# A change to a kernel

A Trainium2 kernel in raw Bass. Each change is traced through the code before it is run; then its result is given, and at the end why.

## The inputs

From the reference program:

~~~python
D_MODEL = 1024
BATCH = 1
SEQ = 512
DEPTH = 2
N_MEM = 256
HEAD_DIM = 64
N_MEM_HEADS = 4
MEM_WIDTH = N_MEM_HEADS * HEAD_DIM
CONV_WIDTH = D_MODEL - MEM_WIDTH
CONV_K = 3
N_Q_HEADS = CONV_WIDTH // HEAD_DIM
N_KV_HEADS = 4
GROUP = N_Q_HEADS // N_KV_HEADS
Q_WIDTH = N_Q_HEADS * HEAD_DIM
KV_WIDTH = N_KV_HEADS * HEAD_DIM
A_PROJ = 3 * CONV_WIDTH + MEM_WIDTH
B_PROJ = Q_WIDTH + MEM_WIDTH
WINDOW = 128
BLOCK = 128
REL_BUCKETS = 32
REL_MAX_DIST = 128
D_FF = ((8 * D_MODEL + 3 * 256 - 1) // (3 * 256)) * 256
N_A = DEPTH // 2
N_B = DEPTH - N_A
EPS = 1e-5
DEPTH_2 = 1
NSA_HEADS = 8
NSA_KV_GROUPS = 2
NSA_HEAD_DIM = 64
NSA_WIDTH = NSA_HEADS * NSA_HEAD_DIM
NSA_KV_WIDTH = NSA_KV_GROUPS * NSA_HEAD_DIM
CMP_LEN = 32
CMP_STRIDE = 16
CMP_HIDDEN = 256
SEL_BLOCK = 64
SEL_TOPN = 16
WINDOW_2 = 512
Q_BLOCK = 128
ROPE_THETA = 500000.0
ROPE_DIM = NSA_HEAD_DIM // 4
RET_HEADS = 4
RET_QK_DIM = 128
RET_V_DIM = 256
RET_QK_WIDTH = RET_HEADS * RET_QK_DIM
RET_CHUNK = 128
def setup_inputs(seed=0):
    out = dict(first_inputs(seed))
    for name, value in second_inputs(seed + 1).items():
        if name != "x":
            out[name + "_2"] = value
    return out
def setup_inputs(seed=0):
    import zlib
    import numpy as np
    out = dict(_drawn_inputs(seed))
    spreads = {}
    factors = {'kv_norm': 4.045,
     'b_sinks': 6.336,
     'mem_norm': 7.334,
     'b_nsa_gate_2': 8.0,
     'cmp_pe_k_2': 64.0,
     'cmp_pe_v_2': 8.0}
    for name, (base, spread) in spreads.items():
        noise = np.random.default_rng([zlib.crc32(name.encode()), seed]).standard_normal(out[name].shape)
        drawn = base * np.exp(spread * noise) if base else spread * noise
        out[name] = __import__('jax').numpy.asarray(drawn.astype(out[name].dtype))
    for name, factor in factors.items():
        out[name] = (out[name] * factor).astype(out[name].dtype)
    return out
~~~

## The kernel

This version passes the check below. Parts that the changes do not touch are left out, as marked.

~~~python
import math
import concourse.bass as bass
import numpy as np
from concourse import mybir
F32 = mybir.dt.float32
R32 = mybir.dt.float32r
BF16 = mybir.dt.bfloat16
ACT = mybir.ActivationFunctionType
ALU = mybir.AluOpType
AX = mybir.AxisListType
P = 128
S = 512
D = 1024
KT = D // P
NMEM = 256
HD = 64
FF = 2816
FT = FF // P
HALF = FT // 2
TB = S // P
CT = 6
RAW = 4
SLOT = HALF * P
SCALE = HD ** -0.5
EPS_A = 1e-5
EPS_B = 1e-6
# ... lines 27 to 32 stand in the diff
N_MEMKV = 5
N_CONV = 13
N_OUT0 = 28
# ... lines 36 to 46 left out
N_SECOND = 184
N_GATE = 194
N_RET = 195
N_ZN = 211
N_MA = 215
N_ZR = 231
N_MB = 239
N_FIN = 255
N_END = 263
# ... lines 56 to 60 left out
NCMP = 31
CLEN = 32
CSTRIDE = 16
GH = 4
# ... lines 65 to 68 left out
def out_index(n):
    return n if n <= N_DOWN0 else n - 8 if n <= N_DOWN1 else n - 16
def build(nc, a, out):
    K1 = 1024
    ROW = 2 * K1
# ... lines 74 to 78 left out
    g0 = (limit - 2 * FT * ROW) // ROW * ROW
    rest = [g0 + 2 * FT * ROW]
    def at(name, shape, dtype, offset):
        return nc.alloc_sbuf_tensor_at(name, shape, dtype, offset=offset)
    def sb(region, name, shape, dtype=F32):
        size = int(np.prod(shape[1:])) * (2 if dtype == BF16 else 4)
        t = at(name, shape, dtype, region[0])
        region[0] += (size + 31) // 32 * 32
        return t
    x = sb(main, "x", [P, KT, S])
    a_hi = sb(main, "a_hi", [P, KT, S], R32)
    a_lo = sb(main, "a_lo", [P, KT, S], R32)
    raw = sb(main, "raw", [P, RAW, SLOT])
    w_hi = sb(main, "w_hi", [P, 2, SLOT], R32)
    w_lo = sb(main, "w_lo", [P, 2, SLOT], R32)
    tmp_at = main[0]
    tmp = sb(main, "tmp", [P, 4, S])
    rstd = sb(main, "rstd", [P, S])
# ... lines 97 to 104 left out
    w2 = sb(main, "w2", [P, 2, 2, HD])
    ident = sb(main, "ident", [P, P])
    masks = sb(main, "masks", [P, 2 * P + TB * NCMP], BF16)
    vc = sb(main, "vc", [NCMP, 2, HD])
    ones = sb(lead, "ones", [P, P])
    gate_n = sb(lead, "gate_n", [P, TB, 24])
    hid = sb(lead, "hid", [P, 2, 2, 2 * NCMP])
    gains = sb(rest, "gains", [P, 8, KT])
    conv_w = sb(rest, "conv_w", [P, CT, 3])
    sinks = sb(rest, "sinks", [P, 12])
# ... lines 115 to 121 stand in the diff
    d32 = sb(rest, "d32", [P, 32])
    ssq = sb(rest, "ssq", [P, TB])
    bn6 = sb(rest, "bn6", [P, TB, 6])
    bn2 = sb(rest, "bn2", [P, 2, TB, 2])
    var = sb(rest, "var", [P, TB])
    rs = sb(rest, "rs", [P, TB])
# ... lines 128 to 163 left out
    bias = at("bias", [P, 12, 256], F32, g0 + 74 * K1)
# ... lines 165 to 172 left out
    p_n = at("p_n", [P, 2, GH, S], F32, g0 + 12 * K1)
    rope_n = at("rope_n", [P, 2, S], F32, g0 + 28 * K1)
    rot_r = at("rot_r", [P, 2, S], F32, g0 + 28 * K1)
    vs = at("vs", [P, TB, P], F32, g0 + 32 * K1)
    vw = at("vw", [P, TB, P], F32, g0 + 34 * K1)
    rope_r = at("rope_r", [P, 2, S], F32, g0 + 36 * K1)
# ... lines 179 to 184 stand in the diff
    w1 = at("w1", [P, 2, CLEN // 2, 256], F32, g0 + 56 * K1)
    qr = at("qr", [P, RH, S], F32, g0 + 56 * K1)
    kr = at("kr", [P, RH, S], F32, g0 + 64 * K1)
    vr = at("vr", [P, TB, RH * RDV], F32, g0 + 72 * K1)
    ya_hi = at("ya_hi", [P, GH, S], R32, g0)
    ya_lo = at("ya_lo", [P, GH, S], R32, g0 + 8 * K1)
# ... lines 191 to 204 left out
    ps = nc.alloc_psum_tensor("ps", [P, 8, S], F32)
    def sem(name):
        return nc.alloc_semaphore(name)
    raw_in = [sem(f"raw_in{i}") for i in range(RAW)]
# ... lines 209 to 216 left out
    w_hi_ready = sem("w_hi_ready")
    w_lo_ready = sem("w_lo_ready")
    blk_done = sem("blk_done")
    lin_read = sem("lin_read")
# ... lines 221 to 289 left out
    small2_in = sem("small2_in")
# ... lines 291 to 302 left out
    cmp_turned = sem("cmp_turned")
    cmp_hid = sem("cmp_hid")
    cmp_mm = sem("cmp_mm")
# ... lines 306 to 312 stand in the diff
    cm_step = sem("cm_step")
    cm_exp = sem("cm_exp")
    cm_probs = sem("cm_probs")
# ... lines 316 to 343 left out
    scratch = nc.dram_tensor("rel_scratch", (12, P, NREL), F32, kind="Internal").ap()
# ... lines 345 to 357 left out
    NS_FIRST, RT_FIRST = N_RET, N_ZN + 2
    def ns_unit(u):
        return u // 4, u % 4 // 2, u % 2, (u // 4 + 1) * P
# ... lines 361 to 367 stand in the diff
        ROPE[N_RET + 4 * h] = (1, qr[:, h, :])
        ROPE[N_RET + 4 * h + 1] = (1, kr[:, h, :])
    TURN = {N_SECOND + 2: vs[:], N_SECOND + 3: vw[:]}
    for f in range(2 * RH):
        TURN[N_RET + 4 * (f // 2) + 2 + f % 2] = vr[:, :, f * P:(f + 1) * P]
# ... lines 373 to 402 left out
    def bank_of(n):
        if n >= N_SECOND:
            if n < N_GATE:
                return n % 4
            return 0 if n < RT_FIRST + 6 else n % 2
        if n < N_CONV:
            return n % 6
        if n < N_QM1:
            return n % 2
        if n < N_QM1 + 4:
            return (0, 1, 6, 1)[n - N_QM1]
        return 4 if n >= N_OUT1 + 5 and n % 2 else 0
    with nc.Block() as block:
        @block.sync
        def _(sp):
            def load(n, slot, src, w):
                sp.wait_ge(w_lo_ready, n - (RAW - 1))
                sp.dma_start(raw[:, slot, 0:w], src).then_inc(raw_in[slot], 16)
            mid = KT * P // 2
            sp.dma_start(raw[:, 0, 0:mid], a["w8"][0][:, 0:mid]).then_inc(first_in, 16)
            for j in (1, 3):
                sp.dma_start(x[:, 2 * j:2 * j + 2, :], a["xT"][:, 2 * j:2 * j + 2, :]).then_inc(x_in[j], 16)
                if j == 1:
                    sp.dma_start(raw[:, 0, mid:KT * P], a["w8"][0][:, mid:KT * P]).then_inc(raw_in[0], 16)
            for n in range(1, RAW):
                sp.dma_start(raw[:, n, 0:KT * P], a["w8"][n]).then_inc(raw_in[n], 16)
            sp.dma_start(ident[:], a["ident"]).then_inc(const_in, 16)
            sp.dma_start(conv_w[:], a["conv_w"]).then_inc(const_in, 16)
            sp.dma_start(memx[:], a["memT"]).then_inc(mem_in, 16)
            sp.dma_start(onehot[:], a["onehot"]).then_inc(small_in, 16)
# ... lines 433 to 439 stand in the diff
                for j in range(RAW):
                    load(i * RAW + j, j, a["w8"][i * RAW + j], KT * P)
            with sp.Fori(0, 2 * KT // RAW, 1) as i:
                for j in range(RAW):
                    load(i * RAW + (N_DOWN0 + j), j, a["w_down"][i * RAW + j], SLOT)
# ... lines 445 to 450 left out
            with sp.Fori(0, (N_DOWN1 - N_FFN1) // RAW, 1) as i:
                for j in range(RAW):
                    load(i * RAW + (N_FFN1 + j), j, a["w8"][i * RAW + (N_DOWN0 + N_OUT1 - N_QM1 + j)], KT * P)
            with sp.Fori(0, 2 * KT // RAW, 1) as i:
                for j in range(RAW):
                    load(i * RAW + (N_DOWN1 + j), j, a["w_down"][i * RAW + (2 * KT + j)], SLOT)
            for n in range(N_SECOND, N_GATE):
# ... lines 458 to 467 stand in the diff
                         KT * P)
            with sp.Fori(0, (N_ZR - N_MA) // RAW, 1) as i:
                for j in (0, 2):
                    load(i * RAW + (N_MA + j), (N_MA + j) % RAW, a["w8b"][i * 2 + (B_MA + j // 2)], KT * P)
                    load(i * RAW + (N_MA + j + 1), (N_MA + j + 1) % RAW, a["w_nsa_o"][i * 2 + j // 2], GH * P)
            with sp.Fori(0, (N_END - N_ZR) // RAW, 1) as i:
                for j in range(RAW):
                    load(i * RAW + (N_ZR + j), (N_ZR + j) % RAW, a["w8b"][i * RAW + (B_MA + KT + j)], KT * P)
            sp.wait_ge(zl_ready, GH + KT)
            sp.dma_start(g_post[:], a["norm_post"].partition_broadcast(P)).then_inc(post_in, 16)
            for b in (1, 0, 2, 3):
                if b == 0:
                    sp.wait_ge(out_pool, 1)
                else:
                    sp.wait_ge(out_dve, b)
                sp.dma_start(out[b * P:(b + 1) * P, :], o_t[:, b, :]).then_inc(out_done, 16)
            sp.wait_ge(out_done, 16 * TB)
        @block.gpsimd
        def _(pool):
            pool.memset(ones[:], 1.0).then_inc(ones_ready, 1)
# ... lines 488 to 539 left out
            for i, n in enumerate(m for t in range(N_SECOND, N_END) for m in handled(t) if m in ROPE):
                kind, dst = ROPE[n]
                pool.wait_ge(rope_in, 16 * 2)
                pool.wait_ge(lin_read, out_index(n) + 1)
# ... lines 544 to 548 left out
                pool.tensor_tensor(dst, dst, turned, ALU.add).then_inc(rope_ready, 1)
# ... lines 550 to 566 left out
        def _(act):
# ... lines 568 to 571 left out
            def split(n, w, slot=None, raw_slot=None, count=None):
                slot = n % 2 if slot is None else slot
                raw_slot = n % RAW if raw_slot is None else raw_slot
                act.wait_ge(raw_in[raw_slot], 16 * (n // RAW + 1) if count is None else count)
                if not isinstance(n, int) or n >= 2:
                    act.wait_ge(blk_done, n - 1)
                act.activation(w_hi[:, slot, 0:w], raw[:, raw_slot, 0:w], ACT.Copy)\
                    .then_inc(w_hi_ready, 1)
            def square(v, k, slot, src, cols=S, first=False):
# ... lines 581 to 585 left out
                act.activation(sq[:, slot, 0:cols], src, ACT.Square).then_inc(sq_ready, 1)
# ... lines 587 to 589 left out
            def spread(v, dst, cols=S):
                act.wait_ge(norm_spread, v + 1)
                act.activation(dst, ps[:, stat_bank, 0:cols], ACT.Copy).then_inc(rstd_ready, 1)
            def residual(k, q, v, g, slot, first=False):
                act.wait_ge(lin_read, q + 1)
# ... lines 595 to 621 left out
            def mem_out(layer, t):
                act.wait_ge(mem_pv, 2 * layer + t + 1)
                dst = ym_hi[:, t, :] if layer else y_hi[:, CT + t, :]
# ... lines 625 to 653 left out
            for n in range(N_QM0, N_OUT0 + 1):
# ... lines 655 to 668 left out
                if n == 4:
                    act.wait_ge(table_mm, 1)
                    act.activation(table[:], ps[0:12, 6, 0:NREL], ACT.Copy, scale=-1.0).then_inc(table_ready, 1)
                    act.wait_ge(small_in, 16 * 4)
                    act.activation(sinks[:], sinks[:], ACT.Copy, scale=-1.0).then_inc(sinks_ready, 1)
# ... lines 674 to 690 left out
            def ffn(layer, n0, v, q0, r0):
                def body(i, first=False, last=False):
                    for j in range(2):
# ... lines 694 to 703 left out
                        act.wait_ge(lin_read, q + 1)
                        act.activation(tmp[:, 2 * j, :], tmp[:, 2 * j, :], ACT.Silu).then_inc(silu_ready, 1)
# ... lines 706 to 708 left out
                        act.activation(g_hi[:, m, :], tmp[:, 2 * j + 1, :], ACT.Copy).then_inc(g_hi_ready, 1)
# ... lines 710 to 731 left out
            act.wait_ge(lin_read, out_index(N_QM1))
            act.wait_ge(table_out, 16)
            rows = bass.AP(tensor=scratch.tensor, offset=scratch.offset + P - 1,
                           ap=[[NREL - 1, P], [P * NREL, 12], [1, 256]])
            act.dma_start(bias[:], rows).then_inc(bias_in, 16)
# ... lines 737 to 754 left out
            def sw_out(u):
                hp, b, _, _ = sw_unit(u)
                act.wait_ge(sw_pv, u + 1)
                act.activation(y_hi[:, GROUP * hp:GROUP * hp + GROUP, b * P:(b + 1) * P],
                               ps[:, 1, 0:GROUP * P].rearrange("p (g t) -> p g t", g=GROUP),
                               ACT.Copy).then_inc(ys_hi_ready, 1)
# ... lines 761 to 786 left out
            act.wait_ge(lin_read, out_index(N_SECOND))
            act.dma_start(rope_n[:], a["rope"][0]).then_inc(rope_in, 16)
            act.dma_start(rope_r[:], a["rope"][1]).then_inc(rope_in, 16)
            def ns_exps(u):
                b, jp, br, keys = ns_unit(u)
                act.wait_ge(ns_max, u + 1)
                if u >= 2:
                    act.wait_ge(ns_turned, GH * (u - 1))
                for j in range(GH):
                    act.activation(p_n[:, u % 2, j, 0:keys], ps[:, 2 + j, 0:keys], ACT.Exp,
                                   bias=nmx[:, u % 2, j:j + 1], accum_out=den[:, u % 2, j:j + 1])\
                        .then_inc(ns_exp, 1)
            def ns_normalise(u):
                keys = ns_unit(u)[3]
                act.wait_ge(ns_den, 2 * u + 2)
                act.wait_ge(ns_exp, GH * u + GH)
# ... lines 803 to 805 left out
            def ns_evac(u, js):
# ... lines 807 to 809 left out
                for j in js:
                    act.wait_ge(ns_turned, GH * u + j + 1)
# ... lines 812 to 814 left out
            def ns_out(u):
                b, jp, br, keys = ns_unit(u)
                if jp and br:
                    act.wait_ge(ns_pv, u + 1)
                    act.activation(oa[:, :, b * P:(b + 1) * P],
                                   ps[:, 1, :].rearrange("p (j t) -> p j t", j=GH), ACT.Copy)\
                        .then_inc(oa_ready, 1)
# ... lines 822 to 827 stand in the diff
                act.activation(tmp[:, e % 4, :], tmp[:, e % 4, :], func).then_inc(gated, 1)
            def rounded(i, src, dst):
                act.wait_ge(prod_ready, i + 1)
                act.activation(dst, src, ACT.Copy).then_inc(zh_ready, 1)
# ... lines 832 to 850 left out
            for n in range(N_SECOND, N_END):
# ... lines 852 to 854 left out
                    ns_evac(n - 1 - NS_FIRST, (1,))
                if NS_FIRST + 2 <= n <= NS_FIRST + NS:
                    ns_out(n - 2 - NS_FIRST)
# ... lines 858 to 864 stand in the diff
                if NS_FIRST < n <= NS_FIRST + NS:
                    ns_evac(n - 1 - NS_FIRST, (2, 3))
                if n == NS_FIRST + NS:
                    ns_out(NS - 1)
                if n == N_SECOND + 3:
                    spread(V_LAST, rstd[:])
                if n == N_SECOND + 4:
                    spread(V_PRE, acc2[:])
                if n == N_SECOND + 8:
                    act.wait_ge(cmp_hidden, 1)
                    for i in range(2):
                        rows = slice(HD * i, HD * i + 2 * NCMP)
# ... lines 877 to 886 stand in the diff
                    act.wait_ge(cm_step, 5)
                    act.activation(p_c[:], p_c[:], ACT.Exp).then_inc(cm_exp, 1)
                if NS_FIRST < n < NS_FIRST + NS:
                    ns_normalise(n - NS_FIRST)
                if n == RT_FIRST - 1:
                    act.wait_ge(ns_turned, GH * NS)
# ... lines 893 to 895 left out
            for b in range(TB):
                act.wait_ge(fin_done, b + 1)
                act.wait_ge(zl_ready, GH + 2 * KT)
# ... lines 899 to 901 left out
        def _(dve):
            def split(n, w, slot=None, raw_slot=None):
                slot = n % 2 if slot is None else slot
                raw_slot = n % RAW if raw_slot is None else raw_slot
                dve.wait_ge(w_hi_ready, n + 1)
                dve.tensor_tensor(w_lo[:, slot, 0:w], raw[:, raw_slot, 0:w],
                                  w_hi[:, slot, 0:w].bitcast(F32), ALU.subtract).then_inc(w_lo_ready, 1)
# ... lines 909 to 913 left out
            def variance(v, eps, tiles=TB):
                dve.wait_ge(norm_sum, v + 1)
                dve.tensor_scalar(var[:, 0:tiles], ps[:, stat_bank, 0:tiles], 1.0 / D, eps,
                                  ALU.mult, ALU.add).then_inc(norm_var, 1)
# ... lines 918 to 923 left out
            def scaled(n, bank, dst, factor=None):
                dve.wait_ge(blk_done, n + 1)
# ... lines 926 to 929 left out
                ins.then_inc(lin_read, 1)
            def memory_scaled(n, bank, dst):
                dve.wait_ge(blk_done, n + 1)
                dve.tensor_tensor(dst, ps[:, bank, 0:NMEM], rmem[:], ALU.mult).then_inc(lin_read, 1)
            def residual(k, n, bank):
                dve.wait_ge(blk_done, n + 1)
                dve.tensor_tensor(x[:, k, :], x[:, k, :], ps[:, bank, :], ALU.add).then_inc(lin_read, 1)
# ... lines 937 to 942 left out
            def mem_normalise(layer, t, r):
# ... lines 944 to 947 left out
                dve.tensor_tensor(pm[:, r], pm[:, r], den[:, r, :].unsqueeze(2).to_broadcast([P, TB, NMEM]),
                                  ALU.mult).then_inc(mem_probs, 1)
# ... lines 950 to 962 left out
            dve.tensor_tensor(w_lo[:, 0, 0:mid], raw[:, 0, 0:mid], w_hi[:, 0, 0:mid].bitcast(F32),
                              ALU.subtract).then_inc(first_lo, 1)
            for k in range(KT):
                operand(k, G_MIX0, k + 1)
                if k == 1:
                    dve.wait_ge(w_hi_ready, 1)
                    dve.tensor_tensor(w_lo[:, 0, mid:KT * P], raw[:, 0, mid:KT * P],
                                      w_hi[:, 0, mid:KT * P].bitcast(F32), ALU.subtract)\
                        .then_inc(w_lo_ready, 1)
                if k == 5:
                    split(1, KT * P)
            def l0_epilogue(n):
# ... lines 975 to 992 left out
                elif what == 1:
                    scaled(n, bank, v_s[:])
                    dve.wait_ge(lin_read, n + 1)
                    dve.tensor_tensor(v_s[:], v_s[:], u_s[:], ALU.mult).then_inc(conv_step, 1)
# ... lines 997 to 999 left out
                    for back in (1, 2):
                        dve.wait_ge(conv_step, 5 * i + 1 + back)
                        dve.scalar_tensor_tensor(y_s[:, back:S], v_s[:, 0:S - back],
                                                 conv_w[:, i, 2 - back:3 - back], y_s[:, back:S],
                                                 ALU.mult, ALU.add).then_inc(conv_step, 1)
                else:
                    scaled(n, bank, u_s[:])
                    dve.wait_ge(lin_read, n + 1)
                    dve.tensor_tensor(y_s[:], y_s[:], u_s[:], ALU.mult).then_inc(conv_step, 1)
# ... lines 1009 to 1011 left out
            def mv_evac(t):
                dve.wait_ge(mv_turned, t + 1)
                dst = (mv0, mv1)[t // 2][:, :, t % 2 * P:(t % 2 + 1) * P]
# ... lines 1015 to 1065 left out
            def ffn(layer, n0, v, q0):
                def body(i, first=False, last=False):
                    for j in range(2):
# ... lines 1069 to 1083 left out
                        dve.wait_ge(lin_read, q + 2)
                        dve.tensor_tensor(tmp[:, 2 * j + 1, :], tmp[:, 2 * j, :], tmp[:, 2 * j + 1, :],
                                          ALU.mult).then_inc(gu_ready, 1)
# ... lines 1087 to 1149 left out
            def sw_out(u):
                hp, b, _, _ = sw_unit(u)
                dve.wait_ge(ys_hi_ready, u + 1)
                dve.tensor_tensor(y_lo[:, GROUP * hp:GROUP * hp + GROUP, b * P:(b + 1) * P],
                                  ps[:, 1, 0:GROUP * P].rearrange("p (g t) -> p g t", g=GROUP),
                                  y_hi[:, GROUP * hp:GROUP * hp + GROUP, b * P:(b + 1) * P].bitcast(F32),
                                  ALU.subtract).then_inc(ys_lo_ready, 1)
# ... lines 1157 to 1216 left out
            def rotate(n):
                kind, i = ROPE[n][0], turned_before(n)[0]
                dve.wait_ge(rope_in, 16 * 2)
                if kind:
                    dve.wait_ge(lin_read, out_index(n) + 1)
                    first = sum(ROPE[m][0] == 0 for m in ROPES)
                    dve.wait_ge(rope_ready, max(first, i - 1))
                    src, sin, dst = strip_of(n), rope_r[:, 1, :], rot_r[:, i % 2, :]
                    dve.tensor_tensor(dst[0:HD], src[HD:P], sin[HD:P], ALU.mult)
                    dve.tensor_tensor(dst[HD:P], src[0:HD], sin[0:HD], ALU.mult).then_inc(rope_sin, 1)
                    return
                dve.wait_ge(lin_read, out_index(n) + 1)
                if i >= 2:
                    dve.wait_ge(rope_ready, i - 1)
                dst = t2[:, i % 2, :]
# ... lines 1232 to 1237 stand in the diff
                    .then_inc(turn_ready, 1)
            def windows_of(i, g, odd):
                if i == 0:
# ... lines 1241 to 1247 stand in the diff
                    ls = slice(CSTRIDE // 2 * w, CSTRIDE // 2 * (w + 1))
                    place = pe2[of, i, odd, ls].unsqueeze(2).to_broadcast([HD, CSTRIDE // 2, NCMP])
                    dve.tensor_tensor(windows[i][to, ls, g * NCMP:(g + 1) * NCMP],
                                      src[:, :, w:w + NCMP, odd], place, ALU.add).then_inc(windows_ready, 1)
# ... lines 1252 to 1265 left out
            def cmp_normalise():
# ... lines 1267 to 1274 left out
                dve.wait_ge(gate_ready, 1)
                w = d32[:].rearrange("p (b j g) -> p b j g", b=TB, j=GH)
                gates = gate_n[:].rearrange("p b (g j r) -> p b j g r", g=2, j=GH)[:, :, :, :, 0]
                dve.tensor_tensor(w, w, gates, ALU.mult).then_inc(cm_probs, 1)
# ... lines 1279 to 1286 left out
            def ns_normalise(u):
                b, jp, br, keys = ns_unit(u)
                dve.wait_ge(ns_exp, GH * u + GH)
                dve.reciprocal(den[:, u % 2, :], den[:, u % 2, :]).then_inc(ns_den, 1)
                dve.wait_ge(ns_den, 2 * u + 1)
                dve.wait_ge(gate_ready, 1)
# ... lines 1293 to 1300 left out
            def ns_evac(u):
# ... lines 1302 to 1304 left out
                dve.wait_ge(ns_turned, GH * u + 1)
# ... lines 1306 to 1333 left out
            def ret_norm(h):
# ... lines 1335 to 1337 left out
                for ic in range(TB):
                    dve.tensor_scalar(on[:, ic, :], ret_bank(ic), bn2[:, h % 2, ic, 0:1],
                                      bn2[:, h % 2, ic, 1:2], ALU.subtract, ALU.mult).then_inc(rt_norm, 1)
# ... lines 1341 to 1343 left out
            def left_over(i, src, hi, lo):
                dve.wait_ge(zh_ready, i + 1)
                dve.tensor_tensor(lo, src, hi.bitcast(F32), ALU.subtract).then_inc(zl_ready, 1)
            def epilogue(n):
                bank, q = bank_of(n), out_index(n)
                e = gated_index(n)
                t = tmp[:, e % 4, :]
                if n == N_SECOND + 1:
# ... lines 1352 to 1358 stand in the diff
                    before = n - 4 if n < N_RET else n - 2
                    if before in ROPE and (n < N_RET or before >= N_RET):
                        dve.wait_ge(rope_ready, read_of(before)[0])
                    if before in TURN and (n < N_RET or before >= N_RET):
                        dve.wait_ge(turn_ready, read_of(before)[1])
                    if n in (N_RET, N_RET + 1):
# ... lines 1365 to 1367 left out
                elif n < N_MA or N_ZR <= n < N_MB:
# ... lines 1369 to 1377 left out
                    dve.tensor_tensor(t, t, o, ALU.mult).then_inc(prod_ready, 1)
                    left_over(k, t, hi[:, i, :], lo[:, i, :])
                elif n < N_ZR:
# ... lines 1381 to 1383 left out
                    else:
                        dve.wait_ge(blk_done, n + 1)
                        dve.wait_ge(gated, e + 1)
                        dve.tensor_tensor(merged[:, i, :], t, ps[:, bank, :], ALU.mult).then_inc(lin_read, 1)
                elif n < N_FIN:
# ... lines 1389 to 1391 left out
                    else:
                        dve.wait_ge(blk_done, n + 1)
                        dve.wait_ge(gated, e + 1)
                        dve.tensor_tensor(t, t, ps[:, bank, :], ALU.mult).then_inc(lin_read, 1)
                        dve.wait_ge(lin_read, q + 1)
                        dve.tensor_tensor(t, t, merged[:, i, :], ALU.add).then_inc(prod_ready, 1)
                        left_over(12 + i, t, mg_hi[:, i, :], mg_lo[:, i, :])
            for n in range(N_SECOND, N_END):
                if n == N_SECOND + 3:
                    dve.wait_ge(rstd_ready, V_LAST + 1)
# ... lines 1402 to 1410 stand in the diff
                if NS_FIRST < n <= NS_FIRST + NS:
# ... lines 1412 to 1418 stand in the diff
                if n == NS_FIRST:
                    cmp_maxima()
                if NS_FIRST < n <= NS_FIRST + NS:
# ... lines 1422 to 1425 left out
                if n == N_SECOND + 2:
                    dve.wait_ge(norm_sum, V_PRE + 1)
                    dve.wait_ge(norm_pow, V_LAST + 1)
                    dve.tensor_tensor(rs3[:], rs[:], rs[:], ALU.mult).then_inc(pre_step, 1)
# ... lines 1430 to 1433 left out
                    dve.tensor_scalar(var[:], rs3[:], 1.0 / D, EPS_B, ALU.mult, ALU.add).then_inc(norm_var, 1)
                    dve.wait_ge(norm_pow, V_PRE + 1)
                    dve.tensor_tensor(rs2[:], rs2[:], rs[:], ALU.mult).then_inc(pre_step, 1)
# ... lines 1437 to 1447 left out
                if N_MA + 4 <= n < N_MA + 4 + KT:
                    k = n - N_MA - 4
                    dve.wait_ge(rstd_ready, V_PRE + 1)
                    dve.scalar_tensor_tensor(x[:, k, :], x[:, k, :], gains[:, G_FINAL, k:k + 1], acc2[:],
                                             ALU.mult, ALU.mult).then_inc(x1_ready, 1)
# ... lines 1453 to 1458 left out
                if n == N_GATE:
                    dve.wait_ge(cmp_mm, 1)
                    dve.wait_ge(kc_clear, 1)
                    for g in range(2):
                        rows = slice(HD * g, HD * g + HD)
                        dve.tensor_copy(kc[rows, g * NCMP:(g + 1) * NCMP], ps[rows, 4, 256:256 + NCMP])\
                            .then_inc(cmp_ready, 1)
                    dve.tensor_copy(vc[:], ps[0:NCMP, 7, 256:256 + P].rearrange("p (g d) -> p g d", g=2))\
                        .then_inc(cmp_ready, 1)
# ... lines 1468 to 1481 left out
            def post_scale(b):
                dve.wait_ge(post_rs, b + 1)
                dve.scalar_tensor_tensor(o_t[:, b, :], ps[:, 2 * b:2 * b + 2, :].rearrange("p h f -> p (h f)"),
                                         rs[:, b:b + 1], g_post[:], ALU.mult, ALU.mult).then_inc(fin_scaled, 1)
# ... lines 1486 to 1502 left out
        def _(pe):
            def strip(n, hi, lo, bank, kt=KT, k0=0, cols=S, slot=None, start=True, stop=True,
                      ready=None, rows=P, late=None,
                      aside=None, tiles=None):
                slot = n % 2 if slot is None else slot
                if isinstance(n, int) and n == 0:
                    pe.wait_ge(first_lo, 1)
                else:
                    pe.wait_ge(w_lo_ready, n + 1)
# ... lines 1512 to 1515 left out
                for at, k in enumerate(order):
                    if late and k == late[2][0]:
                        pe.wait_ge(late[0], late[1])
                    if isinstance(n, int) and n == 0 and k == kt // 2:
                        pe.wait_ge(w_lo_ready, 1)
# ... lines 1521 to 1528 left out
                    if at == kt - 1:
                        ins.then_inc(blk_done, 1)
# ... lines 1531 to 1543 left out
            def mem_scores_of(layer, t):
# ... lines 1545 to 1549 left out
                if layer:
                    pe.wait_ge(lin_read, out_index(N_QM1 + 1) + 1)
                else:
                    pe.wait_ge(lin_read, N_CONV)
                for b in range(TB):
                    for r in range(2):
                        rows = slice(HD * r, HD * r + HD)
# ... lines 1557 to 1670 left out
            def sw_scores_of(u):
# ... lines 1672 to 1677 left out
                for g in range(GROUP):
                    for s in range(2):
                        rows = slice(HD * s, HD * s + HD)
# ... lines 1681 to 1770 left out
            def turn(n):
                pe.wait_ge(lin_read, out_index(n) + 1)
# ... lines 1773 to 1776 left out
            def bank_read(n):
                if n in ROPE:
                    pe.wait_ge(rope_ready, read_of(n)[0])
                else:
                    pe.wait_ge(turn_ready, read_of(n)[1])
# ... lines 1782 to 1812 left out
            def cmp_scores():
                pe.wait_ge(cmp_ready, 3)
                bank_read(N_SECOND + 7)
                pe.wait_ge(lin_read, out_index(N_SECOND + 9) + 1)
# ... lines 1817 to 1826 left out
            def ns_scores_of(u):
                b, jp, br, keys = ns_unit(u)
                if u:
                    pe.wait_ge(ns_exp, GH * u)
# ... lines 1831 to 1901 left out
            def x1_turn(k):
                pe.wait_ge(x1_ready, KT)
                pe.wait_ge(rt_att, TB * RH)
                if k >= 2:
                    pe.wait_ge(x1_turned, k - 1)
# ... lines 1907 to 1912 stand in the diff
                pe.wait_ge(w_lo_ready, n + 1)
                pe.wait_ge(zl_ready, GH + KT + i + 1)
                order = [(b, h) for b in ((1, 2, 3, 0) if i == 0 else range(TB)) for h in range(2)]
                for b, h in order:
                    if i == 0 and b == 0:
                        pe.wait_ge(lin_read, out_index(N_FIN - 1) + 1)
# ... lines 1919 to 1926 left out
                if i < KT - 1:
                    ins.then_inc(blk_done, 1)
# ... lines 1929 to 1945 left out
            for n in range(N_SECOND, N_END):
# ... lines 1947 to 1955 left out
                if n == N_SECOND + 1:
                    sums(V_LAST)
                    pe.wait_ge(acc2_ready, 1 + KT)
                    for c in range(TB):
                        ins = pe.matmul(ps[:, stat_bank, TB + c:TB + c + 1], acc2[:, c * P:(c + 1) * P],
                                        ones[:, 0:1], start=True, stop=True)
                    ins.then_inc(norm_sum, 1)
                if n == N_SECOND + 3:
                    spread(V_LAST)
# ... lines 1965 to 1984 stand in the diff
                    else:
                        if ns_unit(u - 1)[2]:
                            pe.wait_ge(cm_pT, u // 2)
                        for m in on_tensor(n - 1):
                            bank_read(m)
                        ns_turn(u, (0, 1))
                        if u < NS - 1:
# ... lines 1992 to 2001 stand in the diff
                if n == N_SECOND + 8:
                    hidden()
                if n == N_SECOND + 9:
                    hidden_turn()
                if n == N_GATE:
                    compressed()
                if n == RT_FIRST:
                    pe.wait_ge(ns_exp, GH * NS)
# ... lines 2010 to 2017 left out
                last = [m for m in range(N_SECOND, n) if bank_of(m) == bank_of(n)]
                if last:
                    pe.wait_ge(lin_read, out_index(last[-1]) + 1)
                if n == N_MA + 1:
                    pe.wait_ge(zl_ready, GH)
                if n == N_MB + 1:
# ... lines 2024 to 2034 stand in the diff
    return w.reshape(k // P, P, n // P, P).transpose(2, 1, 0, 3).reshape(n // P, P, -1)
LOW = [0, 1, 2, 6, 7, 8]
HIGH = [3, 4, 5, 9, 10, 11]
def head_order():
    return np.concatenate([np.arange(h * HD, (h + 1) * HD) for p in zip(LOW, HIGH) for h in p])
# ... lines 2040 to 2078 left out
def kernel(**inputs):
# ... lines 2080 to 2094 left out
    q_n, k_c, v_c, k_s, v_s, k_w, v_w, g_n, z_n, q_r, k_r, v_r, z_r, m_a, m_b = np.split(w2_in, cuts, axis=1)
# ... lines 2096 to 2099 left out
    def cmp_first(v):
        return v.reshape(CLEN // 2, 2, HD, 256).transpose(1, 2, 0, 3).reshape(P, CLEN // 2, 256)
    def cmp_places(v):
        places = v.reshape(CLEN // 2, 2, HD).transpose(2, 1, 0)
        return np.concatenate([places, places])
    arrays = {
# ... lines 2106 to 2118 stand in the diff
        "w8": np.concatenate([a_in[18:20], triple[0], mkv[0][:2], mkv[1][:2], mkv[0][2:], mkv[1][2:],
                              *triple[1:], strips(w["a_w_out"][0]), pairs(0), b_in[6:8],
                              w_kv[0:3:2], b_in[0:3], w_kv[1:4:2], b_in[3:6], pairs(1)]),
        "w_out_first": b_out[:, :, FIRST_TILES].reshape(KT, P, -1),
        "w_out_late": b_out[:, :, LATE_TILES].reshape(KT, P, -1),
        "w_down": np.concatenate([strips(w["w_down"][i]).reshape(KT, P, 2, SLOT).transpose(0, 2, 1, 3)
# ... lines 2125 to 2146 left out
~~~

## The check

Each version is built for the chip and then run in the instruction-level simulator with its race detector on. The run must end, and the outputs must be finite and agree with the reference within bounds. A version can fail by a data race, a semaphore race, a deadlock, NaN or inf, wrong values, a read of memory that it has not written, or a refusal by the build. The simulator fills memory that was never written with NaN and refuses most reads of bytes that still belong to an earlier tile. The race detector takes semaphore waits and drains, with what follows from them, as order. Queue order serves between TensorE's matmuls and transposes, except in the row-tile case below; on another engine it does not order a compute instruction's write after an earlier compute instruction's read, whatever the distance. It also counts as data races, when nothing orders them, two engines on one PSUM bank and 32-partition quadrant, reads included; two matmuls from different row tiles of one tiling mode into one bank and quadrant; and two Pool instructions in which different Q7 cores both read or both write the same 16 partitions, the cores being counted from each operand's start partition. A wait on an engine's compute instruction covers its earlier compute instructions. Most reads of SBUF or PSUM bytes last written under another tensor's name are refused, padding included.

## Change 1, to the kernel above

~~~diff
--- before.py
+++ after.py
@@ -27,6 +27,7 @@
 MASKED = -1.0e30
 GROUP = 3
 NREL = 383
+GW = 32
 (G_MEM, G_MIX0, G_FFN0, G_KV, G_MIX1, G_FFN1, G_FINAL, G_PRE) = range(8)
 N_QM0 = 0
 N_CONV0 = 2
@@ -115,7 +116,6 @@
     half = sb(rest, "half", [P, TB])
     pe2 = sb(rest, "pe2", [P, 2, 2, CLEN // 2])
     kc = sb(rest, "kc", [P, 2 * NCMP])
-    gate_b = sb(rest, "gate_b", [24, 1])
     rs2 = sb(rest, "rs2", [P, TB])
     rs3 = sb(rest, "rs3", [P, TB])
     nm32 = sb(rest, "nm32", [P, 32])
@@ -179,6 +179,8 @@
     kcr = at("kcr", [P, S], F32, g0 + 40 * K1)
     vcr = at("vcr", [P, S], F32, g0 + 42 * K1)
     oa = at("oa", [P, GH, S], F32, g0 + 40 * K1)
+    gate_rows = at("gate_rows", [2 * GW, 24], F32, g0 + 46 * K1)
+    gate_b = at("gate_b", [1, 24 * TB], F32, g0 + 47 * K1)
     hidT = at("hidT", [2 * NCMP, 2, 256], F32, g0 + 16 * K1)
     p_c = at("p_c", [P, 2, GH * 2, 2, NCMP], F32, g0 + 48 * K1)
     pT_c = at("pT_c", [NCMP, GH * P], F32, g0 + 52 * K1)
@@ -306,7 +308,7 @@
     kc_clear = sem("kc_clear")
     cmp_ready = sem("cmp_ready")
     x1_ready = sem("x1_ready")
-    gate_sig = sem("gate_sig")
+    gate_in = sem("gate_in")
     gate_mm = sem("gate_mm")
     gate_ready = sem("gate_ready")
     cm_scores = sem("cm_scores")
@@ -361,7 +363,7 @@
     def short(n):
         return N_MA <= n < N_ZR and (n - N_MA) % 2 == 1
     def width(n):
-        return 24 * KT if n == N_GATE else GH * P if N_MA <= n < N_ZR and (n - N_MA) % 2 else KT * P
+        return GW * KT if n == N_GATE else GH * P if N_MA <= n < N_ZR and (n - N_MA) % 2 else KT * P
     ROPE = {N_SECOND: (0, kcr[:]), **{N_SECOND + 4 + t: (0, qn[:, t, :]) for t in range(GH)},
             N_SECOND + 8: (0, ks[:]), N_SECOND + 9: (0, kw[:])}
     for h in range(RH):
@@ -433,7 +435,7 @@
             sp.dma_start(rb[0:32, :], a["rel_bias"]).then_inc(small_in, 16)
             sp.dma_start(rb[32:33, :], a["masked"]).then_inc(small_in, 16)
             sp.dma_start(sinks[:], a["sinks"].partition_broadcast(P)).then_inc(small_in, 16)
-            for dst, src in ((w2, "cmp_w2"), (masks, "masks"), (gate_b, "gate_b")):
+            for dst, src in ((w2, "cmp_w2"), (masks, "masks")):
                 sp.dma_start(dst[:], a[src]).then_inc(small2_in, 16)
             sp.dma_start(pe2[:], a["cmp_pe"]).then_inc(small2_in, 16)
             with sp.Fori(1, N_DOWN0 // RAW, 1) as i:
@@ -458,10 +460,12 @@
                 if n == N_SECOND + RAW:
                     sp.wait_ge(lin_read, out_index(N_SECOND))
                     sp.dma_start(w1[:, 0], a["cmp_w1"][0]).then_inc(w1k_in, 16)
+                    sp.dma_start(gate_rows[:], a["gate_rows"]).then_inc(gate_in, 16)
+                    sp.dma_start(gate_b[:], a["gate_b"]).then_inc(gate_in, 16)
                 if n == N_SECOND + RAW + 2:
                     sp.dma_start(w1[:, 1], a["cmp_w1"][1]).then_inc(w1v_in, 16)
                 load(n, n % RAW, a["w8b"][n - N_SECOND], KT * P)
-            load(N_GATE, N_GATE % RAW, a["w_gates"], 24 * KT)
+            load(N_GATE, N_GATE % RAW, a["w_gates"], GW * KT)
             with sp.Fori(0, (N_MA - N_RET) // RAW, 1) as i:
                 for j in range(RAW):
                     load(i * RAW + (N_RET + j), (N_RET + j) % RAW, a["w8b"][i * RAW + (N_GATE - N_SECOND + j)],
@@ -822,6 +826,13 @@
             def ret_evac(h):
                 act.wait_ge(rt_turned, 2 * h + 2)
                 act.activation(ob[h // 2][:, h % 2 * 2 + 1, :], ps[:, 7, :], ACT.Copy).then_inc(rt_ob1, 1)
+            def gate_split():
+                by_tile = w_hi[:, N_GATE % 2, 0:2 * GW * KT].rearrange("p (k h c) -> p k h c", k=KT, h=2)
+                act.wait_ge(raw_in[N_GATE % RAW], 16 * (N_GATE // RAW + 1))
+                act.wait_ge(blk_done, N_GATE - 1)
+                act.activation(by_tile[:, :, 0, :],
+                               raw[:, N_GATE % RAW, 0:GW * KT].rearrange("p (k c) -> p k c", k=KT), ACT.Copy)\
+                    .then_inc(w_hi_ready, 1)
             def gate_strip(n, func):
                 e = gated_index(n)
                 act.wait_ge(lin_read, out_index(n) + 1)
@@ -858,7 +869,9 @@
                 if n > N_SECOND:
                     if not short(n):
                         epilogue(n - 1)
-                    if n + 1 < N_END:
+                    if n + 1 == N_GATE:
+                        gate_split()
+                    elif n + 1 < N_END:
                         split(n + 1, width(n + 1))
                     if short(n):
                         epilogue(n - 1)
@@ -877,10 +890,9 @@
                         act.activation(hidT[:, i, :], ps[rows, 4, 0:256], ACT.Gelu_apprx_tanh)\
                             .then_inc(cmp_gelu, 1)
                 if n == N_RET:
-                    act.wait_ge(small2_in, 16 * 4)
-                    act.wait_ge(lin_read, out_index(N_GATE) + 1)
-                    act.activation(tmp[0:24, 2, :], tmp[0:24, 2, :], ACT.Sigmoid, bias=gate_b[:])\
-                        .then_inc(gate_sig, 1)
+                    act.wait_ge(gate_mm, 1)
+                    act.activation(gate_n[:], ps[:, 6, 0:24 * TB].rearrange("p (b c) -> p b c", b=TB), ACT.Sigmoid)\
+                        .then_inc(gate_ready, 1)
                 if NS_FIRST <= n < NS_FIRST + NS:
                     ns_exps(n - NS_FIRST)
                 if n == NS_FIRST:
@@ -1232,6 +1244,12 @@
                 dve.stream_shuffle(dst, strip_of(n), PARTNER).then_inc(rope_turned, 1)
                 dve.wait_ge(rope_turned, i + 1)
                 dve.tensor_tensor(dst, dst, rope_n[:, 1, :], ALU.mult).then_inc(rope_sin, 1)
+            def gate_split():
+                by_tile = w_hi[:, N_GATE % 2, 0:2 * GW * KT].rearrange("p (k h c) -> p k h c", k=KT, h=2)
+                dve.wait_ge(w_hi_ready, N_GATE + 1)
+                dve.tensor_tensor(by_tile[:, :, 1, :],
+                                  raw[:, N_GATE % RAW, 0:GW * KT].rearrange("p (k c) -> p k c", k=KT),
+                                  by_tile[:, :, 0, :].bitcast(F32), ALU.subtract).then_inc(w_lo_ready, 1)
             def turn(n):
                 dve.wait_ge(turn_mm, turned_before(n)[1] + 1)
                 dve.tensor_copy(TURN[n], ps[:, turn_bank(n), :].rearrange("p (b f) -> p b f", b=TB))\
@@ -1241,7 +1259,7 @@
                     dve.wait_ge(rope_ready, 1)
                 else:
                     dve.wait_ge(lin_read, out_index(N_SECOND + 1) + 1)
-                dve.wait_ge(small2_in, 16 * 4)
+                dve.wait_ge(small2_in, 16 * 3)
                 of, to = slice(HD * g, HD * g + HD), slice(HD * odd, HD * odd + HD)
                 src = (kcr, vcr)[i][of].rearrange("p (c l o) -> p l c o", l=CSTRIDE // 2, o=2)
                 for w in range(2):
@@ -1352,7 +1370,7 @@
                     scaled(n, bank, vcr[:])
                 elif n == N_GATE:
                     dve.wait_ge(blk_done, n + 1)
-                    dve.tensor_tensor(tmp[0:24, 2, :], ps[0:24, bank, :], rstd[0:24, :], ALU.mult)\
+                    dve.tensor_tensor(tmp[0:2 * GW, 2, :], ps[0:2 * GW, bank, :], rstd[0:2 * GW, :], ALU.mult)\
                         .then_inc(lin_read, 1)
                 elif n < N_ZN:
                     head = (n - N_RET) % 4 if n >= N_RET else -1
@@ -1402,9 +1420,6 @@
                     epilogue(N_SECOND)
                     epilogue(N_SECOND + 1)
                 if n == N_RET + 1:
-                    dve.wait_ge(gate_mm, 1)
-                    dve.tensor_copy(gate_n[:], ps[:, 6, 0:24 * TB].rearrange("p (b c) -> p b c", b=TB))\
-                        .then_inc(gate_ready, 1)
                     ns_normalise(0)
                 if n >= N_SECOND + 3:
                     epilogue(n - 1)
@@ -1412,7 +1427,9 @@
                     ns_evac(n - 1 - NS_FIRST)
                 if RT_FIRST + 1 <= n < RT_FIRST + 1 + RH:
                     ret_statistics(n - RT_FIRST - 1)
-                if N_SECOND < n < N_END - 1:
+                if n + 1 == N_GATE:
+                    gate_split()
+                elif N_SECOND < n < N_END - 1:
                     split(n + 1, width(n + 1))
                 if NS_FIRST <= n < NS_FIRST + NS:
                     ns_maxima(n - NS_FIRST)
@@ -1907,6 +1924,23 @@
                 for b in range(TB):
                     ins = pe.transpose(ps[:, 2 + k % 2, b * P:(b + 1) * P], x[:, k, b * P:(b + 1) * P], ident[:])
                 ins.then_inc(x1_mm, 1)
+            def gates_of(n):
+                slot, bank = n % 2, bank_of(n)
+                pe.wait_ge(w_lo_ready, n + 1)
+                for k in range(KT):
+                    both = w_hi[:, slot, 2 * GW * k:2 * GW * (k + 1)]
+                    pe.matmul(ps[0:2 * GW, bank, :], both, a_hi[:, k, :], start=k == 0, stop=False)
+                    ins = pe.matmul(ps[0:2 * GW, bank, :], both, a_lo[:, k, :], start=False, stop=k == KT - 1)
+                ins.then_inc(blk_done, 1)
+            def gate_rows_of():
+                pe.wait_ge(lin_read, out_index(N_GATE) + 1)
+                pe.wait_ge(gate_in, 16 * 2)
+                bank_read(N_SECOND + 3)
+                pe.matmul(ps[:, 6, 0:24 * TB], ones[0:1, :], gate_b[:], start=True, stop=False)
+                for b in range(TB):
+                    ins = pe.matmul(ps[:, 6, 24 * b:24 * b + 24], tmp[0:2 * GW, 2, b * P:(b + 1) * P],
+                                    gate_rows[:], start=False, stop=b == TB - 1)
+                ins.then_inc(gate_mm, 1)
             def final_rows(i):
                 n = N_FIN + i
                 slot = n % 2
@@ -1965,20 +1999,14 @@
                 if n == N_SECOND + 4:
                     pe.wait_ge(rstd_ready, V_LAST + 1)
                     spread(V_PRE)
-                    pe.wait_ge(small2_in, 16 * 4)
+                    pe.wait_ge(small2_in, 16 * 3)
                 if NS_FIRST + 2 <= n <= NS_FIRST + NS:
                     ns_values(n - 2 - NS_FIRST)
-                if n == N_RET + 1:
-                    pe.wait_ge(gate_sig, 1)
-                    bank_read(N_SECOND + 9)
-                    for b in range(TB):
-                        ins = pe.transpose(ps[:, 6, 24 * b:24 * b + 24], tmp[0:24, 2, b * P:(b + 1) * P],
-                                           ident[0:24, 0:24])
-                    ins.then_inc(gate_mm, 1)
                 if NS_FIRST < n <= NS_FIRST + NS:
                     u = n - 1 - NS_FIRST
                     if u == 0:
                         pe.wait_ge(gate_ready, 1)
+                        bank_read(N_SECOND + 9)
                         ns_scores_of(1)
                         pe.wait_ge(cm_step, 5)
                         ns_turn(0, (0, 1))
@@ -1992,10 +2020,11 @@
                             ns_scores_of(u + 1)
                     ns_turn(u, (2, 3))
                 if n == NS_FIRST:
-                    pe.wait_ge(lin_read, out_index(N_GATE) + 1)
+                    pe.wait_ge(lin_read, out_index(N_GATE))
                     pe.wait_ge(cmp_ready, 3)
                     bank_read(N_SECOND + 8)
                     ns_scores_of(0)
+                    gate_rows_of()
                     cmp_scores()
                 if not NS_FIRST < n <= NS_FIRST + NS:
                     turns(n)
@@ -2024,11 +2053,12 @@
                     pe.wait_ge(zl_ready, GH + KT)
                 if N_MA <= n < N_ZR and (n - N_MA) % 2:
                     strip(n, ya_hi, ya_lo, bank_of(n), kt=GH)
+                elif n == N_GATE:
+                    gates_of(n)
                 elif n >= N_MB and (n - N_MB) % 2:
                     strip(n, yb_hi, yb_lo, bank_of(n))
                 else:
                     strip(n, a_hi, a_lo, bank_of(n), ready=(a_lo_ready, 4 * KT) if n == N_SECOND else None,
-                          rows=24 if n == N_GATE else P,
                           aside=(lambda k, n=n: beside_ns(n, k)) if NS_FIRST < n <= NS_FIRST + NS else None)
 def strips(w):
     k, n = w.shape
@@ -2106,13 +2136,15 @@
         "w8b": np.concatenate([strips(k_c), strips(v_c), strips(v_s), strips(v_w), strips(q_n[:, pairs_n]),
                                strips(k_s), strips(k_w), ret, strips(z_n[:, pairs_n]), strips(m_a),
                                strips(z_r), mb_ret, w["w_out_2"].reshape(KT, P, D)]),
-        "w_gates": g_n.reshape(KT, P, 24).transpose(1, 0, 2).reshape(P, KT * 24),
+        "w_gates": np.pad(g_n.reshape(KT, P, 24), ((0, 0), (0, 0), (0, GW - 24))).transpose(1, 0, 2)
+                     .reshape(P, KT * GW),
+        "gate_rows": np.concatenate([np.eye(GW, 24, dtype=np.float32)] * 2),
         "w_nsa_o": strips(w["w_nsa_o_2"][pairs_n]),
         "cmp_w1": np.stack([cmp_first(w["cmp_w1_k_2"]), cmp_first(w["cmp_w1_v_2"])]),
         "cmp_w2": np.stack([w["cmp_w2_k_2"].reshape(2, P, HD), w["cmp_w2_v_2"].reshape(2, P, HD)])
                     .transpose(2, 0, 1, 3),
         "cmp_pe": np.stack([cmp_places(w["cmp_pe_k_2"]), cmp_places(w["cmp_pe_v_2"])], 1),
-        "gate_b": w["b_nsa_gate_2"].reshape(24, 1),
+        "gate_b": np.tile(w["b_nsa_gate_2"], TB).reshape(1, 24 * TB),
         "masks": mask_table(),
         "rope": rotary_tables(),
         "decay": decays(),
~~~

### Trace

1. Hunks in order.
 - `GW = 32` is added.
 - `gate_b` leaves `rest`. `gate_rows` [64, 24] goes to g0+46K and `gate_b` [1, 96] to g0+47K.
 - Semaphore `gate_sig` becomes `gate_in`; `width(N_GATE)` becomes 256.
 - sync: `small2_in` gets three DMAs; two DMAs feed `gate_in`; the gate load is 256 wide.
 - ACT: `gate_split` writes half of `w_hi`; at `N_RET` a Sigmoid reads bank 6 into `gate_n`.
 - DVE: `gate_split` writes the other half of `w_hi`; the `small2_in` wait is 48; the gate epilogue covers 64 partitions; the `gate_n` copy goes.
 - PE: `gates_of` replaces the gate strip, `gate_rows_of` replaces the transposes; waits move.
 - Host: padded `w_gates`, new `gate_rows`, tiled `gate_b`.

2. Small counts. `small2_in` receives w2, masks and pe2: 3 × 16 = 48. Both printed waits became `16 * 3`, and ACT's went with its use of the old `gate_b`. `gate_in` receives 32 and PE waits for `16 * 2`, the full sum, which is the only completion level the Trainium skill's DMA page trusts. No printed line still names `gate_sig`.

3. Does the shared `w_hi` slot race? N_GATE = 194, slot 0, raw slot 2. ACT waits `blk_done` ≥ 193, so strip 192, the last reader of slot 0, is done. It writes [P, 8, 32] at stride 64 elements: 512 of 1408 columns. DVE waits `w_hi_ready` ≥ 195, writes h=1, and reads raw and h=0. Its write follows strip 192 through ACT's wait. PE waits `w_lo_ready` ≥ 195. Strip 196 reuses the slot: ACT waits `blk_done` ≥ 195, which is `gates_of`, itself behind DVE. The raw slot is reloaded after `w_lo_ready`, incremented by the DVE reader. Both splits run at n=193 and replace the ordinary one, so each counter still gains one. No gap appears.

4. `gates_of` by hand. k=0 uses columns 0:64, with `start` only on the `a_hi` matmul; k=3 uses 192:256; k=7 uses 448:512 and stops on `a_lo`. Rows 0-31 accumulate w_hi·(a_hi+a_lo), rows 32-63 w_lo·(a_hi+a_lo). Bank `bank_of(194)` is 0. Its previous strip is 192, and the loop waits `lin_read` of that. `blk_done` rises once, to 195. Operands are R32 on both sides, output 64 × 512 fp32, one bank.

5. Epilogue and values. DVE multiplies 64 partitions by `rstd`, which `spread` fills on all P. Padding columns 24-31 are zero in w, so rows 24-31 and 56-63 are finite zeros. `gate_rows` stacks two eye(32, 24), so output [t, c] = row c + row 32+c. The bias matmul, `ones[0:1, :]` by `gate_b`, adds bias c at column 24b+c, matching `np.tile(..., TB)`. The Sigmoid's "p (b c)" view agrees.

6. Bank 6 accumulation. The first matmul has `start=True` on columns 0:96 over all 128 output partitions; b=0..3 add to columns 0:24, 24:48, 48:72 and 72:96. The PSUM page of the Trainium skill says `first_mm` clears the bank's bits and a flagless matmul adds where the bit is set. All bits of 0:96 are set by the bias, so each add lands. Contractions are 1 and then 64, both starting at partition 0, so no second row tile of one tiling mode is involved.

7. Bank 6 is now written at n=195, earlier than before. Who may still read it? `bank_read(N_SECOND + 3)` waits for the last DVE turn copy of that phase. `cmp_ready` ≥ 3 comes from DVE's last copy at n=194 and covers earlier DVE work. Compression-phase ACT reads precede it through `cmp_gelu`'s chain; the exact banks of `hidden` are left out. Does `cmp_scores`, now after it, use bank 6? The old code wrote bank 6 at n=196 before waiting `cm_step`, which does not settle it. The wait of `cmp_scores` on strip 193 fits bank 1. The next writer of bank 6 comes after `gate_ready` at n=196.

8. The lowered wait `lin_read >= out_index(N_GATE)`: what did the extra one protect? Only epilogue 194, reading bank 0. `ns_scores_of(0)` uses banks 2 to 5, and `gate_rows_of` waits for 194 itself. `ns_scores_of(0)` is br=0 and has `bank_read(N_SECOND + 8)`. `bank_read(N_SECOND + 9)` still stands before `ns_scores_of(1)`, the first br=1 unit.

9. Cycle check at n=195. DVE runs epilogue 194 first, needing `blk_done` 195 from PE's previous iteration. PE then does scores 0, gate rows and cmp scores. ACT waits `gate_mm`, then does its exponentials, which need `ns_max` from DVE. DVE's maxima need only PE. PE at 196 waits `gate_ready`, which ACT gives without needing PE again. No cycle forms.

10. `gate_n` changes writer. Its readers `cmp_normalise` and `ns_normalise` wait `gate_ready` ≥ 1, now from ACT. DVE lost its direct `gate_mm` wait, but `gate_ready` carries it, which also orders later writes of `tmp` slot 2 after PE's read.

11. The new addresses. `gate_rows` takes 96 bytes at 46K and `gate_b` 384 at 47K, inside `oa` (40K-48K). The DMAs wait `lin_read >= out_index(N_SECOND)`, the gate used for `w1`, so layer 1's reads are over. `oa` is first written at unit 3 by ACT, which waited `gate_mm` at 195, so PE's reads precede. Printed neighbours, `vcr` (42K-44K) and `p_c` (48K up), do not touch these bytes. The placements of `windows`, `t2`, `ks` and `kw` are left out; one lying over 46K-48K would spoil the constants. No printed line puts one there.

12. Operand legality. ACT reads PSUM and writes SBUF; DVE reads one PSUM input; the DMAs touch SBUF only. All matmul operands start at partition 0.

13. Weighing: every counted semaphore closes, the arithmetic reproduces gate plus bias, and no cycle appears. The riskiest new access is PE's read of `gate_rows` and `gate_b` at 46K-48K. `gate_in` ≥ 32 closes its order after the DMAs, and ACT's `gate_mm` wait closes `oa`'s overwrite. The residual doubt is an unprinted tensor at those addresses. The forecast is a pass.

Verdict before the run: it passes the check (chance of passing: 73 in 100).

### Result

The version passed the check.

## Why change 1 passed

A near version failed with a data race:

~~~text
PsumBankConflict: PSUM bank conflict (core 0): PE WRITE(ps) and the earlier DVE READ(ps) both use PSUM bank 4, partitions 0-31, and nothing orders them: the earlier instruction is DVE instruction #783 and engine PE is only synchronized with DVE instructions through #782.
Prior Instruction I-4005 : DVE TensorCopy wait:S[kc_clear]>=1 out=[dt.float32@kc_74_set:[[62, 64], [1, 31]]] in=[dt.float32@ps_set+2304:[[4096, 64], [1, 31]]]  update:S[cmp_ready]++1
[cut]
~~~

From that version to this one:

~~~diff
--- before.py
+++ after.py
@@ -2007,4 +2007,5 @@
                     if u == 0:
                         pe.wait_ge(gate_ready, 1)
+                        bank_read(N_SECOND + 9)
                         ns_scores_of(1)
                         pe.wait_ge(cm_step, 5)
@@ -2021,4 +2022,5 @@
                 if n == NS_FIRST:
                     pe.wait_ge(lin_read, out_index(N_GATE))
+                    pe.wait_ge(cmp_ready, 3)
                     bank_read(N_SECOND + 8)
                     ns_scores_of(0)
~~~

The likeliest break is at `if n == NS_FIRST:`. The change lowers the first PE wait from `out_index(N_GATE) + 1` to `out_index(N_GATE)`. The old wait followed epilogue 194, which DVE issues after the `kc` and `vc` copies of `n == N_GATE`, and so ordered those copies too. The lower wait reaches only epilogue 193, which precedes them.

What remains is `pe.wait_ge(cmp_ready, 3)`, before `ns_scores_of(0)`. The count 3 is two `kc` copies and one `vc` copy.

The near version lacks that line there. Its message names a DVE TensorCopy that waits for `kc_clear` and reads `ps_set+2304`. 4 × 512 + 256 = 2304, so this is the g=0 `kc` copy from `ps[rows, 4, 256:256 + NCMP]`, instruction #783, with PE synchronised only through #782. The message is cut before the PE instruction. It is likely the j=2 score of `ns_scores_of(0)`, in bank 4 by `ps[:, 2 + j, 0:keys]`; `cmp_scores` has its own `cmp_ready` wait.

The rule is in the check and in the Trainium skill's PSUM page: two engines on one bank and quadrant need an order, even at different columns. The other added line, `bank_read(N_SECOND + 9)`, concerns another wait; a run without that line alone is not shown.

On a chip. No chip run of this version is shown, and a pass in the simulator leaves that open.

The trace in hindsight. The forecast was right, but step 8, which should have decided it, missed the closing line. It says the extra wait protected "Only epilogue 194, reading bank 0"; the wait also ordered the `kc` copies in bank 4 and the `vc` copy in bank 7. Having listed "banks 2 to 5", the step credited `bank_read(N_SECOND + 8)`, not `cmp_ready`, which step 7 used only for bank 6.

Step 3 says ACT writes "512 of 1408 columns"; ACT writes 8 × 32 = 256, and both splits together fill 512.

Steps 7 and 11 rested on left-out lines: the banks of `hidden` and `cmp_scores`, and the tensors around 46K to 48K. The pass settles those doubts for the simulator.

To carry over. When a wait on an engine's later instruction is lowered, list every earlier instruction of that engine the old count covered, and find for each PSUM bank the next writer uses the wait that still orders it.
